# A change to a kernel

A Trainium2 kernel in raw Bass. Each change is traced through the code before it is run; then its result is given, and at the end why.

## The inputs

From the reference program:

~~~python
D_MODEL = 2048
BATCH = 1
SEQ = 256
DEPTH = 1
CHUNK = 64
Q_BLOCK = 128
POOL_WINDOWS = (2, 4, 8, 16)
POOL_GROUPS = 4
POOL_WIDTH = D_MODEL // 2
POOL_GROUP_DIM = POOL_WIDTH // POOL_GROUPS
N_HEADS = 8
HEAD_DIM = D_MODEL // 32
V_DIM = 2 * HEAD_DIM
QK_WIDTH = N_HEADS * 2 * HEAD_DIM
ATTN_WIDTH = N_HEADS * V_DIM
N_BRANCHES = 2
IN_COLS = POOL_WIDTH + 2 * QK_WIDTH + ATTN_WIDTH + N_BRANCHES * D_MODEL
NUM_BUCKETS = 32
MAX_DISTANCE = 128
PEER_HEADS = 8
N_KEYS = 128
N_EXPERTS = N_KEYS * N_KEYS
PEER_KEY_DIM = 256
PEER_HALF = PEER_KEY_DIM // 2
PEER_TOPK = 16
PEER_TOKEN_BLOCK = 128
PLE_DIM = 256
ALPHA = (2 * DEPTH) ** 0.25
BETA = (8 * DEPTH) ** -0.25
LN_EPS = 1e-5
MASK_VALUE = -1e30
kernel_name = "hybrid_pool_diffattn_peer_deepnorm"
_drawn_inputs = setup_inputs
def setup_inputs(seed: int = 0) -> dict:
    key = jax.random.key(seed)
    ks = jax.random.split(key, 32)
    f32 = jnp.float32
    nrm = lambda k, shape, s: jax.random.normal(k, shape, f32) * s
    L, D = DEPTH, D_MODEL
    return {
        "x": nrm(ks[0], (BATCH, SEQ, D), 1.0),
        "p": nrm(ks[1], (DEPTH, BATCH, SEQ, PLE_DIM), 1.0),
        "ln_in_g": 1.0 + nrm(ks[2], (D,), 0.02),
        "ln_in_b": nrm(ks[3], (D,), 0.02),
        "w_in": nrm(ks[4], (L, D, IN_COLS), D ** -0.5),
        "pool_grp_w": nrm(ks[5], (L, POOL_GROUPS, POOL_GROUP_DIM, POOL_GROUP_DIM), POOL_GROUP_DIM ** -0.5),
        "pool_scale": 1.0 + nrm(ks[6], (L, POOL_WIDTH), 0.1),
        "lambda_q1": nrm(ks[7], (L, HEAD_DIM), 0.1),
        "lambda_k1": nrm(ks[8], (L, HEAD_DIM), 0.1),
        "lambda_q2": nrm(ks[9], (L, HEAD_DIM), 0.1),
        "lambda_k2": nrm(ks[10], (L, HEAD_DIM), 0.1),
        "subln_g": 1.0 + nrm(ks[11], (L, V_DIM), 0.02),
        "w_branch_pool": nrm(ks[12], (L, POOL_WIDTH, D), POOL_WIDTH ** -0.5 * BETA),
        "w_branch_attn": nrm(ks[13], (L, ATTN_WIDTH, D), ATTN_WIDTH ** -0.5 * BETA),
        "gate_b": nrm(ks[14], (L, N_BRANCHES, D), 0.1),
        "w_out": nrm(ks[15], (L, D, D), D ** -0.5 * BETA),
        "ln1_g": 1.0 + nrm(ks[16], (L, D), 0.02),
        "ln1_b": nrm(ks[17], (L, D), 0.02),
        "peer_wq": nrm(ks[18], (L, D, PEER_HEADS * PEER_KEY_DIM), D ** -0.5),
        "peer_keys1": nrm(ks[19], (L, N_KEYS, PEER_HALF), PEER_HALF ** -0.5),
        "peer_keys2": nrm(ks[20], (L, N_KEYS, PEER_HALF), PEER_HALF ** -0.5),
        "peer_u": nrm(ks[21], (L, N_EXPERTS, D), D ** -0.5),
        "peer_v": nrm(ks[22], (L, N_EXPERTS, D), BETA),
        "ple_w": nrm(ks[23], (L, PLE_DIM, D), PLE_DIM ** -0.5 * BETA),
        "ple_gate_w": nrm(ks[24], (L, D, D), D ** -0.5),
        "ln2_g": 1.0 + nrm(ks[25], (L, D), 0.02),
        "ln2_b": nrm(ks[26], (L, D), 0.02),
        "rel_bias": nrm(ks[27], (NUM_BUCKETS, N_HEADS), 0.5),
    }
def setup_inputs(seed=0):
    import zlib
    import numpy as np
    out = dict(_drawn_inputs(seed))
    spreads = {}
    factors = {'lambda_k1': 187.576,
     'lambda_q2': 5.488,
     'lambda_k2': 8.0,
     'subln_g': 4.167,
     'ln2_g': 20.352,
     'ln2_b': 21.593,
     'lambda_q1': 27.642}
    for name, (base, spread) in spreads.items():
        noise = np.random.default_rng([zlib.crc32(name.encode()), seed]).standard_normal(out[name].shape)
        drawn = base * np.exp(spread * noise) if base else spread * noise
        out[name] = __import__('jax').numpy.asarray(drawn.astype(out[name].dtype))
    for name, factor in factors.items():
        out[name] = (out[name] * factor).astype(out[name].dtype)
    return out
~~~

## The kernel

This version passes the check below. Parts that the changes do not touch are left out, as marked.

~~~python
import math
from contextlib import ExitStack
import numpy as np
import concourse.bass as bass
from concourse import mybir
F32 = mybir.dt.float32
F32R = mybir.dt.float32r
BF16 = mybir.dt.bfloat16
U32 = mybir.dt.uint32
ALU = mybir.AluOpType
ACT = mybir.ActivationFunctionType
AX = mybir.AxisListType
P = 128
D = 2048
S = 256
NT = S // P
KD = D // P
HEADS = 8
HD = 64
EPS = 1e-5
DEPTH = 1
ALPHA = (2 * DEPTH) ** 0.25
LAM_INIT = 0.8 - 0.6 * math.exp(-0.3 * 0)
# ... lines 24 to 31 left out
WINDOWS = (2, 4, 8, 16)
# ... lines 33 to 35 left out
BASE = {}
_c = 0
for _name, _n in PHASES:
    BASE[_name] = 2 * _c
    _c += _n
UNITS = 2 * _c
ACT_LEAD = 3
DVE_LEAD = 1
TOPK_CHUNKS = 64
SCRATCH = 104
SCORES = 112
ONES_CUT = 2
# ... lines 48 to 53 stand in the diff
    nb = BUCKETS // 2
    n = np.abs(rel)
    exact = nb // 2
    nf = np.maximum(n, 1).astype(np.float32)
    large = exact + (np.log(nf / np.float32(exact)) / np.float32(math.log(MAX_DISTANCE / exact))
                     * np.float32(nb - exact)).astype(np.int32)
    large = np.minimum(large, nb - 1)
    bucket = (rel > 0) * nb + np.where(n < exact, n, large)
    return (np.arange(BUCKETS)[:, None] == bucket[None, :]).astype(np.float32)
def window_fill():
    t = np.arange(16)
    rows = [w / np.minimum(t + 1, w) for w in WINDOWS]
    return np.ascontiguousarray(np.broadcast_to(np.stack(rows).astype(np.float32), (P, 4, 16)))
class Chain:
# ... lines 68 to 77 left out
    def wait(self):
        self.eng.wait_ge(self.sem, self.n if self.i is None else self.i * self.per + (self.n - self.back))
    def link(self, ins):
        self.tag(ins)
        self.wait()
def hybrid_block_kernel(nc, a, out):
    with ExitStack() as ctx:
# ... lines 85 to 106 left out
        IDENT = nxt("ident", [P, P])
        GB = nxt("gate_b", [P, 32])
        PSC = nxt("pool_scale", [P, 8])
# ... lines 110 to 114 left out
        SSQ = nxt("att_ssq", [P, NT, HEADS])
        SSD = nxt("att_std", [P, NT, HEADS])
        SSR = nxt("att_rstd", [P, NT, HEADS])
        SST = nxt("att_newton", [P, NT, HEADS])
# ... lines 119 to 132 left out
        YAH = at("ya_hi", [P, 8, S], B0, F32R)
        YAL = at("ya_lo", [P, 8, S], B0 + 2048, F32R)
        V = at("v", [P, NT, 1024], B0 + 4096)
# ... lines 136 to 139 left out
        GT = at("gates_t", [P, 32, S], B0 + 8320)
# ... lines 141 to 144 left out
        MH = at("yp_hi", [P, 8, S], B0 + 20608, F32R)
        ML = at("yp_lo", [P, 8, S], B0 + 22656, F32R)
# ... lines 147 to 150 left out
        S0 = at("s_tile0", [P, 2, P], B0 + 26496)
        S1 = at("s_tile1", [P, 2, S], B0 + 26752)
        PT = at("p_t_att", [P, 3, P], B0 + 27264)
        QS = at("q_k_head", [P, 2, S], B0 + 27648)
        ATT = at("att", [P, NT * HEADS, P], B0 + 28160)
# ... lines 156 to 176 left out
        PS = ctx.enter_context(nc.psum_tensor("ps", [P, 8, 512], F32))
# ... lines 178 to 183 left out
        unit_done = sem("unit_done")
        act_evac = sem("act_evac")
        dve_evac = sem("dve_evac")
        joined = sem("joined")
# ... lines 188 to 210 left out
        qs_ready = sem("qs_ready")
        att_scores = sem("att_scores")
# ... lines 213 to 215 left out
        att_probs = sem("att_probs")
        att_probs_t = sem("att_probs_t")
        att_pt_sb = sem("att_pt_sb")
        att_out = sem("att_out")
        att_sb = sem("att_sb")
        att_ms = sem("att_ms")
        att_sd = sem("att_sd")
        att_normed = sem("att_normed")
        ya_t = sem("ya_t")
        yah_ready = sem("yah_ready")
        yal_ready = sem("yal_ready")
        mix_ready = sem("mix_ready")
        yph_ready = sem("yph_ready")
        ypl_ready = sem("ypl_ready")
# ... lines 230 to 258 left out
        def val(i, per, k):
            return k if i is None else i * per + k
# ... lines 261 to 265 left out
        def _(sp):
            for tt in range(NT):
                sp.dma_start(X0[:, tt, :], a["x"][tt * P:(tt + 1) * P, :]).then_inc(x_in[tt], 16)
# ... lines 269 to 273 left out
            def load(i, per, u, src):
                if u >= 4 or i is not None:
                    sp.wait_ge(lo_ready, val(i, per, u - 3))
                sp.dma_start(RAW[:, u % 4, :], src).then_inc(raw_in[u % 4], 16)
            def load_v(u):
                g, ch = u // 2, u % 2
                if u >= 4:
                    sp.wait_ge(lo_ready, u - 3)
# ... lines 282 to 294 left out
            blocks = {"qk": 8, "pool": 0, "gate": 32}
            def src(name, i, c, half):
                cols = slice(half * UNIT, (half + 1) * UNIT)
                k = val(i, 2, c)
                if name in blocks:
                    return a["w_in"][blocks[name] + k, :, cols]
                if name == "vtab":
                    return a["peer_v"][:, k, cols]
# ... lines 303 to 313 stand in the diff
                            for j in range(4):
                                k = i * 4 + j
                                load(i, 4, b + KD * half + j, a[name][k, :, half * UNIT:(half + 1) * UNIT])
                    continue
                with sp.Fori(first, n // 2) as i:
                    for j in range(4):
                        load(i, 4, b + j, src(name, i, j // 2, j % 2))
            sp.wait_ge(spill_out, 32)
            for tt in range(NT):
                for half in range(2):
                    cols = slice(half * (D // 2), (half + 1) * (D // 2))
                    sp.wait_ge(out_ready, 2 * tt + half + 1)
                    sp.dma_start(out[0, tt * P:(tt + 1) * P, cols], RES2[:, tt, cols]).then_inc(out_done, 16)
            sp.wait_ge(out_done, 16 * 2 * NT)
        @block.gpsimd
        def _(pool):
# ... lines 330 to 337 left out
            pool.dma_start(PSC[:, :], a["pool_scale"]).then_inc(small_in, 16)
# ... lines 339 to 349 left out
            pool.dma_start(bias_rows, BR[0:HEADS, :]).then_inc(rel_rows, 16)
# ... lines 351 to 355 left out
            def bias(i):
                if i is not None:
                    pool.wait_ge(att_biased, i)
                for tt in range(NT):
                    keys = P * (tt + 1)
# ... lines 361 to 368 left out
            pool.wait_ge(yal_ready, 4)
# ... lines 370 to 374 left out
            for j in range(4):
                pool.wait_ge(unit_done, BASE["wout"] + 1 + 3 * j)
# ... lines 377 to 380 left out
            for n in range(2):
                pool.wait_ge(unit_done, BASE["wout"] + 16 + 5 * n)
# ... lines 383 to 409 left out
        def _(act):
            def conv(i, per, u):
                act.wait_ge(raw_in[u % 4], 16 * val(i, per // 4, u // 4 + 1))
                if u >= 4 or i is not None:
                    act.wait_ge(unit_done, val(i, per, u - 3))
                nc.scalar.activation(HI[:, u % 4, :], RAW[:, u % 4, :], ACT.Copy).then_inc(hi_ready, 1)
            def run(name, iters, per, slots, pre=None, start=0, stop=None):
                b = BASE[name]
                def body(i):
                    for j in range(per):
                        if pre and j % 2 == 0:
                            pre(i, j // 2)
                        conv(i, per, b + j + ACT_LEAD)
                        if j in slots:
                            slots[j](i)
                if iters == 1:
                    body(None)
                    return
                with act.Fori(start, iters if stop is None else stop) as i:
                    body(i)
            def std_of(n):
                act.wait_ge(var_ready, n)
                nc.scalar.activation(STD[:, :], VE[:, :], ACT.Sqrt).then_inc(std_ready, 1)
            def xt_hi(n, groups=range(8)):
                for g in groups:
                    act.wait_ge(xt_done, 8 * n + g + 1)
                    ps = PS[:, xbank(n, g), :].rearrange("p (k t) -> p k t", k=2)
                    nc.scalar.activation(XH[:, 2 * g:2 * g + 2, :], ps, ACT.Copy).then_inc(xh_ready, 1)
            act.wait_ge(rel_mm, 1)
            nc.scalar.activation(BR[0:HEADS, :], PS[0:HEADS, 0, :], ACT.Copy).then_inc(rel_sb, 1)
# ... lines 440 to 451 left out
            act.wait_ge(unit_done, 16)
# ... lines 453 to 456 left out
            def block_out(name, dst, per):
                def make(q):
                    def slot(i):
                        act.wait_ge(unit_done, val(i, 2 * per, BASE[name] + 2 * q + 2))
                        nc.scalar.activation(dst(i, q), PS[:, 2 * (q % 2), 0:S], ACT.Copy).then_inc(act_evac, 1)
                    return slot
                return make
            qk_flat = QK[:, :, :, :].rearrange("p a h t -> p (a h) t")
            mk = block_out("qk", lambda i, q: qk_flat[:, bass.ds(i * 2 + q, 1), :], 2)
            run("qk", 8, 4, {1: mk(0), 3: mk(1)})
            for q in range(8):
                for j in range(2):
                    conv(None, 4, BASE["pool"] + 2 * q + j + ACT_LEAD)
# ... lines 470 to 475 stand in the diff
                act.wait_ge(unit_done, i * 8 + (BASE["gate"] - 4))
                act.wait_ge(joined, GATE_J)
# ... lines 478 to 491 stand in the diff
            def att_out_slot(i):
                act.wait_ge(att_out, i + 1)
                for tt in range(NT):
                    nc.scalar.activation(PS[:, 7, 256 + tt * P:256 + (tt + 1) * P], PS[:, 7, tt * P:(tt + 1) * P],
                                         ACT.Square, accum_out=SSQ[:, tt, bass.ds(i, 1)])
                for tt in range(NT):
                    ins = nc.scalar.activation(ATT[:, bass.ds(i + tt * HEADS, 1), :].rearrange("p a e -> p (a e)"),
# ... lines 499 to 514 stand in the diff
                                     ACT.Copy, scale=SUBG[:, 0:1]).then_inc(yah_ready, 1)
            def sig_pre(i, c):
                for br in range(2):
                    m = i * 2 + (c + 16 * br)
                    g = GT[:, bass.ds(m, 1), :].rearrange("p a t -> p (a t)")
                    ins = nc.scalar.activation(g, g, ACT.Sigmoid, bias=GB[:, bass.ds(m, 1)])
                ins.then_inc(sig_ready, 1)
            act.wait_ge(joined, WQ_J)
            nc.scalar.preload_act_table(ACT.Sigmoid)
            def merged_hi(i):
                for c in range(2):
                    act.wait_ge(merged_ready, i * 2 + c + 1)
# ... lines 527 to 533 stand in the diff
                if j == 3:
                    act.wait_ge(keys_in, 64)
                    for c in range(2):
                        nc.scalar.activation(YAH[:, c, :], PEMB[:, c, :], ACT.Copy).then_inc(ah_ready, 1)
                if j >= 16:
                    act.wait_ge(plew_in, 64)
                    nc.scalar.activation(PH[:, j - 16, :], PRAW[:, j - 16, :], ACT.Copy).then_inc(plew_hi, 1)
            run("wout", 8, 4, {}, start=5)
            std_of(2)
# ... lines 543 to 561 left out
            for j in range(15, 20):
                conv(None, 4, pb + j + ACT_LEAD)
                if j >= 16:
                    act.wait_ge(unit_done, pb + 16)
                    ple_gate((j - 16) // 2, j % 2)
            run("pleg", 8, 4, {}, start=5)
            act.wait_ge(unit_done, pb + 32)
# ... lines 569 to 571 left out
            def score_out(i, head):
                act.wait_ge(peer_scores, head + 1 if i is None else i)
                nc.scalar.activation(SC[:, bass.ds(2 * head if i is None else i * 2 - 2, 2), :, :]
                                     .rearrange("p j f k -> p (j f k)"), PS[:, 4, :], ACT.Copy).then_inc(peer_sb, 1)
            def wq_body(i):
                for j in range(4):
                    conv(i, 4, BASE["wq"] + j + ACT_LEAD)
                    if j % 2:
                        c = j // 2
                        act.wait_ge(unit_done, val(i, 4, BASE["wq"] + 2 * c + 2))
                        nc.scalar.activation(QH[:, c, :], PS[:, 2 * c, 0:S], ACT.Copy).then_inc(act_evac, 1)
# ... lines 583 to 589 left out
            def sums_a(c):
                def slot(i):
                    act.wait_ge(unit_done, val(i, 8, BASE["u"] + 2 * c + 2))
                    nc.scalar.activation(expert_chunk(i, c), PS[:, 2 * (c % 2), 0:S], ACT.Copy) \
                        .then_inc(act_evac, 1)
                return slot
            def gelu_a(c):
                def slot(i):
                    act.wait_ge(joined, val(i, 4, U_J + c + 1))
                    act.nop(nofuse=True)
                    nc.scalar.activation(expert_chunk(i, c), expert_chunk(i, c), ACT.Gelu).then_inc(gelu_a_done, 1)
# ... lines 601 to 623 left out
            def gelu_chunk(i, c):
                act.wait_ge(unit_done, val(i, 4, BASE["u"] + 2 * TOPK_CHUNKS + 2 * c + 2))
                act.wait_ge(picks_ready, 1)
                act.wait_ge(dve_evac, val(i, 2, 16 + c))
                nc.scalar.activation(HID[:, :], PS[:, 2 * c, 0:S], ACT.Copy).then_inc(act_evac, 1)
                act.wait_ge(joined, val(i, 2, U_J + TOPK_CHUNKS + c + 1))
# ... lines 630 to 662 left out
        def _(dve):
            ch = Chain(dve, dve_self)
            v = nc.vector
            def conv(i, per, u):
                dve.wait_ge(hi_ready, val(i, per, u + 1))
                if u >= 2 or i is not None:
                    dve.wait_ge(unit_done, val(i, per, u - 1))
                v.tensor_tensor(LO[:, u % 2, :], RAW[:, u % 4, :], HI[:, u % 4, :].bitcast(F32), ALU.subtract) \
                    .then_inc(lo_ready, 1)
# ... lines 672 to 727 left out
            for g in range(1, 8):
# ... lines 729 to 734 left out
                if g == 4:
# ... lines 736 to 739 left out
                    v.tensor_reduce(LAM[:, 0:2], LAMW[:, 0:4:2, :], AX.X, ALU.add).then_inc(lam_sum, 1)
# ... lines 741 to 745 left out
            def run(name, iters, per, slots, cper=0, start=0, pre=None):
                b = BASE[name]
                with dve.Fori(start, iters) as i:
                    ch.enter(i, cper, start)
                    for j in range(per):
                        if pre and j % 2 == 0:
                            pre(i, j // 2)
                        conv(i, per, b + j + DVE_LEAD)
                        if j in slots:
                            slots[j](i)
                ch.leave(iters - start)
            def join(i, per, q, dst, bank):
                dve.wait_ge(act_evac, val(i, per, q + 1))
                v.tensor_tensor(dst, PS[:, bank, S:2 * S], dst, ALU.add).then_inc(joined, 1)
            def join_pair(first, dst):
                def make(c):
                    def slot(i):
                        join(i, 2, first + c, dst[:, bass.ds(i * 2 + c, 1), :].rearrange("p a t -> p (a t)"), 2 * c)
# ... lines 764 to 766 left out
            def pool_sums(g):
                dve.wait_ge(const_ready, 3)
                dve.wait_ge(joined, POOL_J + 2 * g + 2)
# ... lines 770 to 777 left out
            def pool_mix(g):
# ... lines 779 to 786 left out
                v.tensor_tensor(ML[:, 2 * g:2 * g + 2, :], cur[:, :, 16:16 + S],
                                MH[:, 2 * g:2 * g + 2, :].bitcast(F32), ALU.subtract).then_inc(mix_ready, 1)
                dve.wait_ge(mix_ready, g + 1)
# ... lines 790 to 797 left out
            def att_bias(i):
                dve.wait_ge(att_scores, i + 1)
                dve.wait_ge(bias_in, i * 32 + 32)
                ch.tag(v.memset(BIAS[0:64, 64:128], MASK))
                ch.link(v.memset(BIAS[0:64, 128 + 192:128 + 256], MASK))
                for br in range(2):
                    ch.tag(v.scalar_tensor_tensor(out=S0[:, br, :], in0=PS[:, 4 + br, 0:P], scalar=SCALE,
                                                  in1=BIAS[:, 0:P], op0=ALU.mult, op1=ALU.add))
                for br in range(2):
                    ins = v.scalar_tensor_tensor(out=S1[:, br, :], in0=PS[:, 4 + br, P:P + S], scalar=SCALE,
                                                 in1=BIAS[:, P:P + S], op0=ALU.mult, op1=ALU.add)
                    if br == 0:
                        ch.tag(ins)
                ins.then_inc(att_biased, 1)
                dve.wait_ge(att_biased, i + 1)
                ch.tag(v.tensor_reduce(NM[:, 0:2], S0[:, :, :], AX.X, ALU.max))
                ch.link(v.tensor_reduce(NM[:, 2:4], S1[:, :, :], AX.X, ALU.max))
                v.tensor_scalar(NM[:, :], NM[:, :], -1.0, None, ALU.mult).then_inc(att_negmax, 1)
            def att_probs_slot(i):
                dve.wait_ge(att_exp, i + 1)
                ch.link(v.reciprocal(RC[:, :], SM[:, :]))
                ch.link(v.tensor_scalar(RC[:, 1:4:2], RC[:, 1:4:2], LAM[:, 0:1], None, ALU.mult))
                for st, r in ((S0, 0), (S1, 2)):
                    ch.tag(v.tensor_scalar(st[:, 0, :], st[:, 0, :], RC[:, r:r + 1], None, ALU.mult))
                ch.wait()
                for st, r in ((S0, 0), (S1, 2)):
                    ins = v.scalar_tensor_tensor(out=st[:, 0, :], in0=st[:, 1, :], scalar=RC[:, r + 1:r + 2],
                                                 in1=st[:, 0, :], op0=ALU.mult, op1=ALU.add)
                ins.then_inc(att_probs, 1)
            def join_gate(c):
                def slot(i):
                    join(i, 4, GATE_J + c, GT[:, bass.ds(i * 4 + c, 1), :].rearrange("p a t -> p (a t)"), 2 * (c % 2))
                return slot
            gate_slots = {0: att_bias, 1: join_gate(0), 2: att_probs_slot, 3: join_gate(1), 5: join_gate(2),
                          7: join_gate(3)}
            for j in range(8):
                conv(0, 8, BASE["gate"] + j + DVE_LEAD)
                if j in gate_slots:
                    gate_slots[j](0)
                if j == 4:
# ... lines 838 to 863 stand in the diff
                                       in0=PS[:, 4 + b, :].rearrange("p (h t) -> p h t", h=2),
# ... lines 865 to 872 stand in the diff
                    ch.tag(v.tensor_tensor(g[0], PS[:, 2 * c, 0:S], g[0], ALU.mult))
                    v.tensor_tensor(g[1], PS[:, 2 * c, S:2 * S], g[1], ALU.mult).then_inc(dve_evac, 1)
                    ch.wait()
                    dve.wait_ge(dve_evac, i * 2 + c + 1)
                    v.tensor_tensor(g[0], g[0], g[1], ALU.add).then_inc(merged_ready, 1)
                return slot
            def merged_lo(i):
                for c in range(2):
                    flat_of = lambda t: t[:, bass.ds(i * 2 + c, 1), :].rearrange("p a t -> p (a t)")
                    dve.wait_ge(ah_ready, i * 2 + c + 1)
                    v.tensor_tensor(flat_of(XL), flat_of(GT), flat_of(XH).bitcast(F32), ALU.subtract) \
                        .then_inc(al_ready, 1)
# ... lines 885 to 891 stand in the diff
                                       op1=ALU.add).then_inc(n_dve, 1)
            first_cols = [(tt, q) for tt in range(NT) for q in (0, 1)]
            last_cols = [(tt, q) for tt in range(NT) for q in (2, 3)]
            for j in range(28):
                conv(None, 4, BASE["wout"] + j + DVE_LEAD)
                if j == 3:
                    for c in range(2):
                        dve.wait_ge(ah_ready, KD + c + 1)
                        v.tensor_tensor(YAL[:, c, :], PEMB[:, c, :], YAH[:, c, :].bitcast(F32), ALU.subtract) \
                            .then_inc(al_ready, 1)
                if 16 <= j < 20:
                    dve.wait_ge(plew_hi, j - 16 + 1)
                    v.tensor_tensor(PL[:, j - 16, :], PRAW[:, j - 16, :], PH[:, j - 16, :].bitcast(F32),
                                    ALU.subtract).then_inc(plew_lo, 1)
                if 20 <= j < 24:
                    if j == 20:
                        dve.wait_ge(unit_done, BASE["wout"] + 16)
# ... lines 909 to 913 left out
            dve.wait_ge(unit_done, BASE["wout"] + 32)
# ... lines 915 to 939 left out
            def join_query(c):
                def slot(i):
                    join(i, 2, WQ_J + c, QH[:, c, :], 2 * c)
# ... lines 943 to 1170 left out
        def _(pe):
            mm = nc.tensor.matmul
# ... lines 1173 to 1177 left out
            def t_unit(i, per, u, bank, half, xh, xl, ks=8, col=0, start=None, stop=None):
                s = (half == 0) if start is None else start
                e = (half == 1) if stop is None else stop
                w = lambda T, r: T[:, r, :].rearrange("p (k c) -> p k c", c=P)
                o = PS[:, bank, col:col + S]
                def his():
                    for k in range(8):
                        mm(o, w(HI, u % 4)[:, k, :], xh[:, ks * half + k, :], start=(s and k == 0), stop=False)
                        mm(o, w(HI, u % 4)[:, k, :], xl[:, ks * half + k, :], start=False, stop=False)
                def los():
                    for k in range(8):
                        r = mm(o, w(LO, u % 2)[:, k, :], xh[:, ks * half + k, :], start=False, stop=(e and k == 7))
                    return r
                use(i, per, u, his, los)
            def w_unit(i, per, u, bank, half):
                w = lambda T, r: T[:, r, :].rearrange("p (k c) -> p k c", c=P)
                def his():
                    for k in range(8):
                        mm(PS[:, bank, :], w(HI, u % 4)[:, k, :],
                           XHL[:, 8 * half + k, :, :].rearrange("p a t -> p (a t)"),
                           start=(half == 0 and k == 0), stop=False)
                def los():
                    for k in range(8):
                        r = mm(PS[:, bank, 0:S], w(LO, u % 2)[:, k, :], XH[:, 8 * half + k, :], start=False,
                               stop=(half == 1 and k == 7))
                    return r
                use(i, per, u, his, los)
# ... lines 1205 to 1234 left out
            mm(PS[0:HEADS, 0, :], TBL[0:BUCKETS, :], OHC[0:BUCKETS, :], start=True, stop=True).then_inc(rel_mm, 1)
# ... lines 1236 to 1264 left out
            for j in range(4):
                if j == 2:
                    pe.wait_ge(xl_ready, 8)
                w_unit(None, 4, BASE["qk"] + j, 2 * (j // 2), j % 2)
            with pe.Fori(1, 8) as i:
                for j in range(4):
                    if j % 2 == 0:
                        pe.wait_ge(joined, i * 2 + (QK_J + j // 2 - 1))
                    w_unit(i, 4, BASE["qk"] + j, 2 * (j // 2), j % 2)
            for q in range(8):
# ... lines 1275 to 1318 stand in the diff
                                r = mm(o, w[:, g, k, m * P:(m + 1) * P], x[:, 2 * (2 * j + g) + k, :],
# ... lines 1320 to 1325 stand in the diff
                    for tt in range(NT):
# ... lines 1327 to 1340 stand in the diff
                    for j in range(2):
                        branch_unit(i, c, j)
            pe.wait_ge(dve_evac, 15)
            for half in range(2):
                for k in range(KD):
                    if half == 0:
                        pe.wait_ge(al_ready, k + 1)
                    n_unit(None, 4, BASE["wout"] + KD * half + k, XH[:, k, :], XL[:, k, :], k == 0, k == KD - 1, half)
                if half == 0:
                    pe.wait_ge(dve_evac, 16)
            def plew_part(half, k, quarters=(0, 1)):
                his, los = n_products(half, YAH[:, k, :], YAL[:, k, :], PH[:, 2 * half + k, :],
# ... lines 1353 to 1380 left out
            def key_scores(queries, f):
                pe.wait_ge(joined, queries)
# ... lines 1383 to 1386 left out
            def wq_body(i):
                for j in range(4):
                    if j % 2 == 0:
                        pe.wait_ge(joined, val(i, 2, WQ_J + j // 2 - 1))
# ... lines 1391 to 1393 left out
                    if j == 0 and i is not None:
                        key_scores(i * 2 + WQ_J, 1).then_inc(peer_scores, 1)
# ... lines 1396 to 1402 left out
            for j in range(8):
                if j % 2 == 0:
                    pe.wait_ge(joined, U_J + j // 2 - 1)
                w_unit(None, 8, BASE["u"] + j, 2 * (j // 2 % 2), j % 2)
                if j == 0:
                    key_scores(WQ_J + 2 * HEADS, 1).then_inc(peer_scores, 1)
            with pe.Fori(1, 16) as i:
                for j in range(8):
                    if j % 2 == 0:
                        pe.wait_ge(joined, i * 4 + (U_J + j // 2 - 1))
                    w_unit(i, 8, BASE["u"] + j, 2 * (j // 2 % 2), j % 2)
            pe.wait_ge(joined, U_J + TOPK_CHUNKS)
# ... lines 1415 to 1421 left out
            def gate_products(i, n):
                pe.wait_ge(oh_ready, val(i, 4, n + 1))
                g = n // 2
                if n % 2 == 0 and (i is not None or g >= 2):
                    pe.wait_ge(g_used, val(i, 2, g - 1))
# ... lines 1427 to 1431 left out
            def b_unit(i, j):
                if j % 2 == 0:
                    pe.wait_ge(joined, val(i, 2, U_J + TOPK_CHUNKS + j // 2 - 1))
# ... lines 1435 to 1468 left out
def kernel(**inputs):
# ... lines 1470 to 1475 left out
    branch = np.concatenate([blocks(f["w_branch_pool"][0]), blocks(f["w_branch_attn"][0])], axis=2)
# ... lines 1477 to 1509 left out
~~~

## The check

Each version is built for the chip and then run in the instruction-level simulator with its race detector on. The run must end, and the outputs must be finite and agree with the reference within bounds. A version can fail by a data race, a semaphore race, a deadlock, NaN or inf, wrong values, a read of memory that it has not written, or a refusal by the build. The simulator fills memory that was never written with NaN and refuses most reads of bytes that still belong to an earlier tile. The race detector takes semaphore waits and drains, with what follows from them, as order. Queue order serves between TensorE's matmuls and transposes, except in the row-tile case below; on another engine it does not order a compute instruction's write after an earlier compute instruction's read, whatever the distance. It also counts as data races, when nothing orders them, two engines on one PSUM bank and 32-partition quadrant, reads included; two matmuls from different row tiles of one tiling mode into one bank and quadrant; and two Pool instructions in which different Q7 cores both read or both write the same 16 partitions, the cores being counted from each operand's start partition. A wait on an engine's compute instruction covers its earlier compute instructions. Most reads of SBUF or PSUM bytes last written under another tensor's name are refused, padding included.

## Change 1, to the kernel above

~~~diff
--- before.py
+++ after.py
@@ -48,6 +48,7 @@
 B_ITERS = 32
 PLE_SLICES = 8
 VT0 = KD + 2
+LAST_GATES = [(None, 0), (28, 0), (28, 1), (29, 0), (29, 1), (None, 1), (30, 0), (30, 1), (31, 0), (31, 1)]
 QK_J, POOL_J, GATE_J, WQ_J, U_J = 0, 16, 24, 56, 72
 def t5_buckets():
     rel = np.arange(REL) - 255
@@ -303,11 +304,20 @@
                 return a[name][k, :, cols]
             for name, n in PHASES[1:]:
                 b = BASE[name]
-                if n == 1:
-                    for h in range(2):
-                        load(None, 4, b + h, src(name, None, 0, h))
+                if name == "grp":
+                    continue
+                if name == "gate":
+                    with sp.Fori(0, 14) as i:
+                        for j in range(4):
+                            load(i, 4, b + j, src(name, i, j // 2, j % 2))
+                    for t, (c, half) in enumerate(LAST_GATES):
+                        load(None, 4, b + 56 + t, src("grp", None, 0, half) if c is None else src(name, None, c, half))
                     continue
                 first = 0
+                if name == "branch":
+                    for j in range(4):
+                        load(None, 4, b + j, src(name, None, j % 2, j // 2))
+                    first = 1
                 if name in ("wout", "pleg"):
                     for half in range(2):
                         with sp.Fori(0, KD // 4) as i:
@@ -470,6 +480,10 @@
                 act.wait_ge(unit_done, BASE["pool"] + 2 * q + 2)
                 nc.scalar.activation(XP[:, q, 16:16 + S], PS[:, 2 * (q % 2), 0:S], ACT.Copy).then_inc(act_evac, 1)
             mk = block_out("gate", lambda i, q: GT[:, bass.ds(i * 4 + q, 1), :], 4)
+            last = BASE["gate"] + 56
+            def last_block(q):
+                act.wait_ge(unit_done, last + (3, 5, 8, 10)[q])
+                nc.scalar.activation(GT[:, 28 + q, :], PS[:, 2 * (q % 2), 0:S], ACT.Copy).then_inc(act_evac, 1)
             def att_pre(i, c):
                 if c != 0:
                     return
@@ -478,14 +492,16 @@
                 nc.scalar.activation(QS[:, :, :], QK[:, :, bass.ds(i, 1), :].rearrange("p a h t -> p a (h t)"),
                                      ACT.Copy).then_inc(qs_ready, 1)
             def att_exp_slot(i):
-                mk(0)(i)
+                mk(0)(i) if i is not None else last_block(0)
+                i = HEADS - 1 if i is None else i
                 act.wait_ge(att_negmax, i + 1)
                 for r in range(4):
                     src = S0[:, r, :] if r < 2 else S1[:, r - 2, :]
                     ins = nc.scalar.activation(src, src, ACT.Exp, bias=NM[:, r:r + 1], accum_out=SM[:, r:r + 1])
                 ins.then_inc(att_exp, 1)
             def att_pt_slot(i):
-                mk(1)(i)
+                mk(1)(i) if i is not None else last_block(1)
+                i = HEADS - 1 if i is None else i
                 act.wait_ge(att_probs_t, i + 1)
                 nc.scalar.activation(PT[:, :, :], PS[:, 6, 0:384].rearrange("p (b q) -> p b q", b=3),
                                      ACT.Copy).then_inc(att_pt_sb, 1)
@@ -499,16 +515,31 @@
                                                PS[:, 7, tt * P:(tt + 1) * P], ACT.Copy)
                 ins.then_inc(att_sb, 1)
             nc.scalar.preload_act_table(ACT.Exp)
-            run("gate", 8, 8, {1: att_exp_slot, 3: att_pt_slot, 4: att_out_slot, 5: mk(2), 7: mk(3)}, pre=att_pre)
-            act.wait_ge(att_ms, 1)
-            nc.scalar.activation(SSD[:, :, :], SST[:, :, :], ACT.Sqrt).then_inc(att_sd, 1)
-            for j in range(2):
-                conv(None, 4, BASE["grp"] + j + ACT_LEAD)
+            run("gate", 8, 8, {1: att_exp_slot, 3: att_pt_slot, 4: att_out_slot, 5: mk(2), 7: mk(3)}, pre=att_pre, stop=7)
+            def pooled_hi(j):
+                act.wait_ge(unit_done, last + (1, 6)[j])
+                for m in range(4 * j, 4 * j + 4):
+                    nc.scalar.activation(MH[:, m, :], PS[:, 1 + 2 * (m // 2 % 2), (m % 2) * S:(m % 2 + 1) * S], ACT.Copy,
+                                         scale=PSC[:, m:m + 1]).then_inc(yph_ready, 1)
             act.wait_ge(small_in, 80)
-            act.wait_ge(unit_done, BASE["grp"] + 2)
-            for m in range(8):
-                nc.scalar.activation(MH[:, m, :], PS[:, m // 2, (m % 2) * S:(m % 2 + 1) * S], ACT.Copy,
-                                     scale=PSC[:, m:m + 1]).then_inc(yph_ready, 1)
+            att_pre(HEADS - 1, 0)
+            for t in range(10):
+                conv(None, 4, last + t + ACT_LEAD)
+                if t == 1:
+                    pooled_hi(0)
+                if t == 2:
+                    att_exp_slot(None)
+                if t == 4:
+                    att_pt_slot(None)
+                if t == 6:
+                    pooled_hi(1)
+                    att_out_slot(HEADS - 1)
+                if t == 7:
+                    last_block(2)
+                    act.wait_ge(att_ms, 1)
+                    nc.scalar.activation(SSD[:, :, :], SST[:, :, :], ACT.Sqrt).then_inc(att_sd, 1)
+                if t == 9:
+                    last_block(3)
             for b in range(4):
                 act.wait_ge(ya_t, b + 1)
                 nc.scalar.activation(YAH[:, 2 * b:2 * b + 2, :], PS[:, 4 + b, :].rearrange("p (h t) -> p h t", h=2),
@@ -527,7 +558,12 @@
                     nc.scalar.activation(XH[:, bass.ds(i * 2 + c, 1), :].rearrange("p a t -> p (a t)"),
                                          GT[:, bass.ds(i * 2 + c, 1), :].rearrange("p a t -> p (a t)"),
                                          ACT.Copy).then_inc(ah_ready, 1)
-            run("branch", 8, 4, {3: merged_hi}, pre=sig_pre)
+            for j in range(4):
+                if j % 2 == 0:
+                    sig_pre(0, j // 2)
+                conv(None, 4, BASE["branch"] + j + ACT_LEAD)
+            merged_hi(0)
+            run("branch", 8, 4, {3: merged_hi}, pre=sig_pre, start=1)
             nc.scalar.preload_act_table(ACT.Sqrt)
             for j in range(20):
                 conv(None, 4, BASE["wout"] + j + ACT_LEAD)
@@ -838,26 +874,48 @@
                     pool_sums(3)
                 if j == 6:
                     pool_mix(3)
-            run("gate", 8, 8, gate_slots, cper=2 + 3 + 2 + 2 + 2, start=1)
-            dve.wait_ge(att_sb, HEADS)
-            v.tensor_scalar(SST[:, :, :], SSQ[:, :, :], 1.0 / P, EPS, ALU.mult, ALU.add).then_inc(att_ms, 1)
-            dve.wait_ge(att_sd, 1)
+            run("gate", 7, 8, gate_slots, cper=2 + 3 + 2 + 2 + 2, start=1)
+            def pooled_lo(j):
+                for m in range(4 * j, 4 * j + 4):
+                    dve.wait_ge(yph_ready, m + 1)
+                    v.scalar_tensor_tensor(out=ML[:, m, :],
+                                           in0=PS[:, 1 + 2 * (m // 2 % 2), (m % 2) * S:(m % 2 + 1) * S],
+                                           scalar=PSC[:, m:m + 1], in1=MH[:, m, :].bitcast(F32),
+                                           op0=ALU.mult, op1=ALU.subtract).then_inc(ypl_ready, 1)
             fl = lambda t: t[:, :, :].rearrange("p a b -> p (a b)")
-            ch.link(v.reciprocal(fl(SSR), fl(SSD)))
-            ch.link(v.tensor_tensor(fl(SSQ), fl(SSR), fl(SSR), ALU.mult))
-            ch.link(v.tensor_tensor(fl(SSQ), fl(SSQ), fl(SST), ALU.mult))
-            f = 1.0 - LAM_INIT
-            ch.link(v.tensor_scalar(fl(SSQ), fl(SSQ), -0.5 * f, 1.5 * f, ALU.mult, ALU.add))
-            ch.link(v.tensor_tensor(fl(SSR), fl(SSR), fl(SSQ), ALU.mult))
-            v.tensor_tensor(ATT[:, :, :], ATT[:, :, :], fl(SSR).unsqueeze(2).to_broadcast([P, 16, P]), ALU.mult) \
-                .then_inc(att_normed, 1)
-            for j in range(2):
-                conv(None, 4, BASE["grp"] + j + DVE_LEAD)
-            for m in range(8):
-                dve.wait_ge(yph_ready, 2 * (m // 2) + 2)
-                v.scalar_tensor_tensor(out=ML[:, m, :], in0=PS[:, m // 2, (m % 2) * S:(m % 2 + 1) * S],
-                                       scalar=PSC[:, m:m + 1], in1=MH[:, m, :].bitcast(F32),
-                                       op0=ALU.mult, op1=ALU.subtract).then_inc(ypl_ready, 1)
+            def att_scale():
+                dve.wait_ge(att_sd, 1)
+                ch.link(v.reciprocal(fl(SSR), fl(SSD)))
+                ch.link(v.tensor_tensor(fl(SSQ), fl(SSR), fl(SSR), ALU.mult))
+                ch.link(v.tensor_tensor(fl(SSQ), fl(SSQ), fl(SST), ALU.mult))
+                f = 1.0 - LAM_INIT
+                ch.link(v.tensor_scalar(fl(SSQ), fl(SSQ), -0.5 * f, 1.5 * f, ALU.mult, ALU.add))
+                ch.link(v.tensor_tensor(fl(SSR), fl(SSR), fl(SSQ), ALU.mult))
+                v.tensor_tensor(ATT[:, :, :], ATT[:, :, :], fl(SSR).unsqueeze(2).to_broadcast([P, 16, P]), ALU.mult) \
+                    .then_inc(att_normed, 1)
+            last = BASE["gate"] + 56
+            for t in range(10):
+                conv(None, 4, last + t + DVE_LEAD)
+                if t == 1:
+                    att_bias(HEADS - 1)
+                    pooled_lo(0)
+                if t == 2:
+                    join_gate(0)(HEADS - 1)
+                if t == 3:
+                    att_probs_slot(HEADS - 1)
+                if t == 4:
+                    join_gate(1)(HEADS - 1)
+                if t == 6:
+                    pooled_lo(1)
+                    dve.wait_ge(att_sb, HEADS)
+                    v.tensor_scalar(SST[:, :, :], SSQ[:, :, :], 1.0 / P, EPS, ALU.mult, ALU.add).then_inc(att_ms, 1)
+                if t == 7:
+                    join_gate(2)(HEADS - 1)
+                if t == 8:
+                    att_scale()
+                if t == 9:
+                    join_gate(3)(HEADS - 1)
+            conv(None, 4, BASE["branch"] + DVE_LEAD)
             for b in range(4):
                 dve.wait_ge(yah_ready, b + 1)
                 v.scalar_tensor_tensor(out=YAL[:, 2 * b:2 * b + 2, :],
@@ -865,8 +923,9 @@
                                        scalar=SUBG[:, 0:1], in1=YAH[:, 2 * b:2 * b + 2, :].bitcast(F32),
                                        op0=ALU.mult, op1=ALU.subtract).then_inc(yal_ready, 1)
             def merge(c):
-                def slot(i):
-                    dve.wait_ge(unit_done, val(i, 4, BASE["branch"] + 2 * c + 2))
+                def slot(i, done=2 * c + 2):
+                    dve.wait_ge(unit_done, val(i, 4, BASE["branch"] + done))
+                    i = 0 if i is None else i
                     dve.wait_ge(sig_ready, i * 2 + c + 1)
                     g = [GT[:, bass.ds(i * 2 + (c + 16 * br), 1), :].rearrange("p a t -> p (a t)")
                          for br in range(2)]
@@ -885,7 +944,12 @@
             def last_merge(i):
                 merge(1)(i)
                 merged_lo(i)
-            run("branch", 8, 4, {1: merge(0), 3: last_merge}, cper=2)
+            for j in range(1, 4):
+                conv(None, 4, BASE["branch"] + j + DVE_LEAD)
+                if j >= 2:
+                    merge(j - 2)(None, j + 1)
+            merged_lo(0)
+            run("branch", 8, 4, {1: merge(0), 3: last_merge}, cper=2, start=1)
             def added(tt, q):
                 x = X0[:, tt, q * 512:(q + 1) * 512]
                 v.scalar_tensor_tensor(out=x, in0=x, scalar=ALPHA, in1=nbank(tt, q), op0=ALU.mult,
@@ -1275,44 +1339,44 @@
                 pe.wait_ge(joined, POOL_J + q - 1)
                 for half in range(2):
                     w_unit(None, 4, BASE["pool"] + 2 * q + half, 2 * (q % 2), half)
+            def att_scores_of(i):
+                pe.wait_ge(qs_ready, i + 1)
+                for tt in range(NT):
+                    for br in range(2):
+                        rows = slice(HD * br, HD * (br + 1))
+                        keys = P * (tt + 1)
+                        r = mm(PS[:, 4 + br, tt * P:tt * P + keys], QS[rows, 0, tt * P:(tt + 1) * P],
+                               QS[rows, 1, 0:keys], start=True, stop=True)
+                r.then_inc(att_scores, 1)
+            def att_turn(i):
+                pe.wait_ge(att_probs, i + 1)
+                nc.tensor.transpose(PS[:, 6, 0:P], S0[:, 0, :], IDENT[:, :])
+                nc.tensor.transpose(PS[:, 6, P:2 * P], S1[:, 0, 0:P], IDENT[:, :])
+                nc.tensor.transpose(PS[:, 6, 2 * P:3 * P], S1[:, 0, P:2 * P], IDENT[:, :]) \
+                    .then_inc(att_probs_t, 1)
+            def att_sum(i):
+                pe.wait_ge(att_pt_sb, i + 1)
+                vv = [V[:, tt, bass.ds(i * P, P)] for tt in range(NT)]
+                mm(PS[:, 7, 0:P], PT[:, 0, :], vv[0], start=True, stop=True)
+                mm(PS[:, 7, P:2 * P], PT[:, 1, :], vv[0], start=True, stop=False)
+                mm(PS[:, 7, P:2 * P], PT[:, 2, :], vv[1], start=False, stop=True).then_inc(att_out, 1)
+            att_steps = {0: att_scores_of, 3: att_turn, 4: att_sum}
             pe.wait_ge(v_ready, 4)
-            with pe.Fori(0, 8) as i:
+            with pe.Fori(0, 7) as i:
                 for j in range(8):
                     if j % 2 == 0:
                         pe.wait_ge(joined, i * 4 + (GATE_J + j // 2 - 1))
                     w_unit(i, 8, BASE["gate"] + j, 2 * (j // 2 % 2), j % 2)
-                    if j == 0:
-                        pe.wait_ge(qs_ready, i + 1)
-                        for tt in range(NT):
-                            for br in range(2):
-                                rows = slice(HD * br, HD * (br + 1))
-                                keys = P * (tt + 1)
-                                r = mm(PS[:, 4 + br, tt * P:tt * P + keys], QS[rows, 0, tt * P:(tt + 1) * P],
-                                       QS[rows, 1, 0:keys], start=True, stop=True)
-                        r.then_inc(att_scores, 1)
-                    if j == 3:
-                        pe.wait_ge(att_probs, i + 1)
-                        nc.tensor.transpose(PS[:, 6, 0:P], S0[:, 0, :], IDENT[:, :])
-                        nc.tensor.transpose(PS[:, 6, P:2 * P], S1[:, 0, 0:P], IDENT[:, :])
-                        nc.tensor.transpose(PS[:, 6, 2 * P:3 * P], S1[:, 0, P:2 * P], IDENT[:, :]) \
-                            .then_inc(att_probs_t, 1)
-                    if j == 4:
-                        pe.wait_ge(att_pt_sb, i + 1)
-                        vv = [V[:, tt, bass.ds(i * P, P)] for tt in range(NT)]
-                        mm(PS[:, 7, 0:P], PT[:, 0, :], vv[0], start=True, stop=True)
-                        mm(PS[:, 7, P:2 * P], PT[:, 1, :], vv[0], start=True, stop=False)
-                        mm(PS[:, 7, P:2 * P], PT[:, 2, :], vv[1], start=False, stop=True).then_inc(att_out, 1)
-            pe.wait_ge(joined, WQ_J)
-            pe.wait_ge(mix_ready, 4)
-            for j in range(2):
-                u = BASE["grp"] + j
+                    if j in att_steps:
+                        att_steps[j](i)
+            def grp_unit(u, j):
                 pe.wait_ge(hi_ready, u + 1)
                 pe.wait_ge(lo_ready, u + 1)
                 wh = HI[:, u % 4, :].rearrange("p (g k c) -> p g k c", g=2, k=2)
                 wl = LO[:, u % 2, :].rearrange("p (g k c) -> p g k c", g=2, k=2)
                 for g in range(2):
                     for m in range(2):
-                        o = PS[:, 2 * j + g, m * S:(m + 1) * S]
+                        o = PS[:, 1 + 2 * g, m * S:(m + 1) * S]
                         n = 0
                         for w, x in ((wh, MH), (wh, ML), (wl, MH)):
                             for k in range(2):
@@ -1320,6 +1384,26 @@
                                        start=(n == 0), stop=(n == 5))
                                 n += 1
                 r.then_inc(unit_done, 1)
+            pe.wait_ge(mix_ready, 4)
+            last = BASE["gate"] + 56
+            grp_unit(last, 0)
+            for j in range(8):
+                if j == 4:
+                    pe.wait_ge(ypl_ready, 4)
+                    grp_unit(last + 5, 1)
+                if j % 2 == 0:
+                    pe.wait_ge(joined, 28 + GATE_J + j // 2 - 1)
+                w_unit(None, 8, last + 1 + j + j // 4, 2 * (j // 2 % 2), j % 2)
+                if j in att_steps:
+                    att_steps[j](HEADS - 1)
+            def branch_unit(i, c, j):
+                t_unit(i, 4, BASE["branch"] + 2 * c + j, 2 * c, j, (MH, YAH)[j], (ML, YAL)[j], ks=0, col=j * S,
+                       start=True, stop=True)
+            def first_branch(u, c, j):
+                t_unit(None, 4, BASE["branch"] + u, 2 * c, j, (MH, YAH)[j], (ML, YAL)[j], ks=0, col=j * S,
+                       start=True, stop=True)
+            pe.wait_ge(ypl_ready, 8)
+            first_branch(0, 0, 0)
             pe.wait_ge(att_normed, 1)
             for b in range(4):
                 for h in range(2):
@@ -1327,14 +1411,11 @@
                         r = nc.tensor.transpose(PS[:, 4 + b, h * S + tt * P:h * S + (tt + 1) * P],
                                                 ATT[:, tt * HEADS + 2 * b + h, :], IDENT[:, :])
                 r.then_inc(ya_t, 1)
-            def branch_unit(i, c, j):
-                t_unit(i, 4, BASE["branch"] + 2 * c + j, 2 * c, j, (MH, YAH)[j], (ML, YAL)[j], ks=0, col=j * S,
-                       start=True, stop=True)
-            for c in range(2):
-                for j in range(2):
-                    if c == 0:
-                        pe.wait_ge(*((ypl_ready, 8), (yal_ready, 4))[j])
-                    branch_unit(None, c, j)
+            pe.wait_ge(joined, WQ_J)
+            first_branch(1, 1, 0)
+            pe.wait_ge(yal_ready, 4)
+            first_branch(2, 0, 1)
+            first_branch(3, 1, 1)
             with pe.Fori(1, 8) as i:
                 for c in range(2):
                     pe.wait_ge(dve_evac, i * 2 + (c - 1))
~~~

### Trace

1. The diff, hunk by hunk.
   - LAST_GATES: new table of ten loads.
   - SP: the gate loop runs 14 trips, then ten loads go to units last..last+9 (last = gate+56). Branch gets four loads in a new order.
   - ACT: `last_block`, head 7 unrolled, `pooled_hi` on PSUM banks 1 and 3, first branch iteration unrolled.
   - DVE: gate loop ends at 7. `pooled_lo`, `att_scale`, head 7 and the first branch iteration are unrolled.
   - PE: attention steps become functions. `grp_unit` uses banks 1 and 3, and the order is grp0, blocks 28 and 29, grp1, blocks 30 and 31, then branch units.
   - Buffers: GT, QS, S0, S1, MH, ML, SST, SSR, ATT. Semaphores: unit_done, hi_ready, lo_ready, act_evac, joined, yph_ready, ypl_ready.

2. Do the weights reach the right unit? The Fori gives units gate+0..55, blocks 0 to 27. The table then gives last+0 grp0, +1 and +2 block 28, +3 and +4 block 29, +5 grp1, +6 and +7 block 30, +8 and +9 block 31. PE uses `last + 1 + j + j // 4`: j=0..3 gives +1..+4 and j=4..7 gives +6..+9, with grp at +0 and +5. These match. For branch, `src(name, None, j % 2, j // 2)` gives (c,half) = (0,0), (1,0), (0,1), (1,1). PE calls (0,0,0), (1,1,0), (2,0,1), (3,1,1), which is the same order.

3. Is each unit converted once? The ACT loop with stop=7 reaches gate+6*8+7+3 = gate+58. The unrolled part gives last+3..last+12, that is gate+59..gate+68 = branch+2. The branch part gives branch+3..+6, and trip i=1 starts at branch+7. The DVE loop ends at gate+56, then last+1..last+10 = branch+0, then branch+1, then +2..+4, and trip 1 starts at branch+5. No gap and no repeat.

4. Can the tail deadlock? Let U be unit_done minus last.
   - ACT t=2 needs U>=3 and negmax 8. PE unit +2 needs lo +2 (DVE t=1), and `att_bias` needs scores issued after unit +1.
   - DVE t=2 `join_gate(0)` needs the ACT evacuation at t=2, which precedes the Exp work.
   - ACT t=4 needs U>=5; unit +4 needs lo +4 from DVE t=3, issued before `att_probs_slot`, which needs att_exp from ACT t=2.
   - grp1 needs ypl_ready 4 (DVE t=1) and lo +5 (DVE t=4). Unit +6 needs joined for block 28 (t=2).
   - ACT t=6 needs U>=6 and att_out 8; att_out needs lo +6 (DVE t=5).
   - ACT t=7 needs U>=8, where lo +7 comes at DVE t=6, before `dve.wait_ge(att_sb, HEADS)`. It then needs att_ms from DVE t=6.
   - DVE t=8 needs att_sd from ACT t=7. DVE t=9 needs U>=10; unit +9 needs lo +9 from t=8.

   Each need is met by something earlier, so no cycle appears in the printed lines.

5. Do the grp indices agree? `o = PS[:, 1 + 2 * g, m * S:...]` for output channel 4j+2g+m. `pooled_hi` reads `1 + 2 * (m // 2 % 2)`: m=0,1 from bank 1, m=2,3 from bank 3, and the same for 4,5 and 6,7. They agree. In-place MH 0..3 is written after unit_done last+1, and grp1 reads only MH and ML 4..7. grp1 reuses banks 1 and 3 after `pe.wait_ge(ypl_ready, 4)`, which follows every ACT and DVE read of grp0.

6. Do ACT and DVE share a bank while the pooled blocks are read? ACT issues, for m=0, a read of bank 1 columns 0:256 with `.then_inc(yph_ready, 1)`, then for m=1 a read of bank 1 columns 256:512 with the second increment. DVE now has `dve.wait_ge(yph_ready, m + 1)`. For m=0 it waits for 1 and reads bank 1. That wait covers ACT's m=0 read, but not its m=1 read, which is in the same bank on all 128 partitions. The removed line waited for `2 * (m // 2) + 2`, which is 2 for m=0, so both ACT reads of the bank were finished.

7. Does another wait order that pair? Before `pooled_lo(0)`, DVE has waited at t=1 for hi_ready last+3, and ACT issued that conversion at its loop step before `last`'s t=0. It has also waited for unit_done last+1, att_scores 8 and bias_in. The scores depend on qs_ready 8, issued by `att_pre` before the t loop. The later `att_biased` and self waits are DVE's own. None follows ACT's m=1 read. In the other direction, ACT's m=1 read waits for nothing from DVE's m=0 read. The pair is therefore unordered.

   The same occurs at m=2 (bank 3, ACT m=3), and in the second half at m=4 and m=6. For m=4, DVE waits for yph_ready 5 while ACT goes straight on to m=5 in bank 1. DVE's last outside waits there are hi_ready last+8 and unit_done last+6, both available before `pooled_hi(1)` finishes. The Trainium skill's PSUM page says that ScalarE and VectorE on one bank and quadrant collide even when both read, and at disjoint columns. The finding stands.

8. Could `first_branch(0, 0, 0)` overwrite bank 0 before block 30 is evacuated? Its own printed waits are ypl_ready 8 and those inside `use`, which is left out. Unit last+9 precedes it on PE and needs lo_ready last+10, issued at DVE t=8. DVE issued `join_gate(2)` at t=7, which itself followed the evacuation by ACT. A wait on DVE's conversion covers its earlier join, so bank 0 is free. `first_branch(1, 1, 0)` takes bank 2 after `pe.wait_ge(joined, WQ_J)`, so that closes too.

9. QS for head 7: `att_pre(HEADS - 1, 0)` waits for unit_done 56+gate-4 = gate+52. Unit gate+51 follows head 6's score matmuls at gate+48, so the old QS reads are over. SST is written after att_sb 8, when all SSQ accumulators are in.

10. First branch merges: `merge(0)(None, 3)` waits for branch+3, so units 0 and 2 in bank 0 are done while unit 3 writes bank 2. `merge(1)(None, 4)` waits for all four. Unit 2's start flag at column 256 clears bits but not the finished data at 0:256. The chain adds two tags per iteration, as `cper=2` says. PE trip 1 waits for dve_evac 1 and 2 before reusing banks 0 and 2.

11. Weighing: loads, conversions, buffer reuse and the wait order hold, so values would be right if the banks did not clash. The one fault is the relaxed yph_ready threshold, first met at m=0: the DVE read of bank 1 is unordered against the ACT read of m=1. It lacks an ordering edge on every schedule, because no semaphore joins the two. The forecast is a data race reported as a PSUM bank conflict between the Activation and Vector engines in the pooled evacuation.

Verdict before the run: it fails with a data race (chance of passing: 6 in 100).

### Result

The version failed with a data race.

~~~text
PsumBankConflict: PSUM bank conflict (core 0): DVE READ(ps) and the earlier Activation READ(ps) both use PSUM bank 1, partitions 0-31, and nothing orders them: the earlier instruction is Activation instruction #265 and engine DVE is only synchronized with Activation instructions through #264.
Prior Instruction I-1257 : ACT Activation out=[dt.float32r@yp_hi_94_set+256:[[2048, 128], [1, 256]]] in=[dt.float32@ps_set+768:[[4096, 128], [1, 256]], 0, dt.float32@pool_scale_61_set+1:[[8, 128], [1, 1]], 0] func=ActivationFunctionType.Copy  update:S[yph_ready]++1
Current Instruction I-2826 : DVE TensorScalarPtr wait:S[yph_ready]>=1 out=[dt.float32r@yp_lo_95_set:[[2048, 128], [1, 256]]] in=[dt.float32@ps_set+512:[[4096, 128], [1, 256]], dt.float32@pool_scale_61_set:[[8, 128], [1, 1]], dt.float32@yp_hi_94_set:[[2048, 128], [1, 256]]] op0=AluOpType.mult reverse0=False op1=AluOpType.subtract reverse1=False apply_transpose=False is_tensor_scalar_addr=False is_scalar_tensor_tensor=True is_tensor_tensor_scan=False negate_second_output=False  update:S[ypl_ready]++1
~~~

## Trying a fix

Step 6 already found this fault. DVE I-2826, waiting only for yph_ready>=1, is the m=0 read in `pooled_lo`; Activation I-1257 (#265) is the m=1 read in `pooled_hi`. Both use bank 1. The wait must count both evacuations of a bank, for all four pairs.

~~~diff
--- before.py
+++ after.py
@@ -878,5 +878,5 @@
             def pooled_lo(j):
                 for m in range(4 * j, 4 * j + 4):
-                    dve.wait_ge(yph_ready, m + 1)
+                    dve.wait_ge(yph_ready, 2 * (m // 2) + 2)
                     v.scalar_tensor_tensor(out=ML[:, m, :],
                                            in0=PS[:, 1 + 2 * (m // 2 % 2), (m % 2) * S:(m % 2 + 1) * S],
~~~

The thresholds become 2, 2, 4, 4, 6, 6, 8, 8, so DVE enters bank 1 or 3 only after both ACT reads of it. ACT then reads the other bank, and grp1 still waits for ypl_ready 4. ACT's second read needs nothing from DVE, so no cycle arises, and no count changes. The remaining risk is a fault in the unrolled tail or first branch that this stop hid; the printed waits there appear to close. Chance of passing: 87 in 100.

The patched version passed the check.

The run confirms that four thresholds of 2, 4, 6 and 8 leave no conflict that the check finds, and that the check finds no second fault in the unrolled tail and first branch; the patched version was not run on a chip. The patch cures the fault. It gives up one overlap, DVE's first block of a bank beside ACT's second, and keeps the rest of the change.

## Why change 1 failed

The deciding rule is in the Trainium skill's PSUM page: ScalarE reads measured against VectorE reads on one bank and quadrant gave error 1004 and mostly wrong data when they overlapped. Before the change, the threshold counted both copies out of a bank. A chip can raise that error and return wrong data where the two reads coincide; this kernel was not run on one.

The trace in hindsight. The forecast was right. Steps 6 and 7 decided it: the first set `m + 1` against two blocks per bank, and the second found no other wait that covers ACT's next read. The patched version, which changes only this line, settles for the simulator the closings on load order, conversion counts, deadlock, bank 0 and 2 reuse and the branch merges. Step 8 relied on the lo_ready wait inside `use`, whose body is left out. The further pairs at m=2, 4 and 6 are named by no message; they follow from the same code and were not run separately.

To carry over. When the waits of a PSUM evacuation shared by ScalarE and VectorE are changed, check that every access the other engine makes to that bank and quadrant, read or write, is ordered before or after it, not just the access to the same columns.
